# A change to a kernel

A Trainium2 kernel in raw Bass. Each change is traced through the code before it is run; then its result is given, and at the end why.

## The inputs

From the reference program:

~~~python
D_MODEL = 1024
BATCH = 1
SEQ = 1024
DEPTH = 1
D_MIX = D_MODEL
HEAD_DIM = 128
GM_HEADS = 4
GM_WIDTH = GM_HEADS * HEAD_DIM
GM_CHUNK = 128
DN_HEADS = 4
DN_DK = 128
DN_DV = 128
DN_KEY = DN_HEADS * DN_DK
DN_VAL = DN_HEADS * DN_DV
DN_CHUNK = 64
CONV_W = 4
D_IN = 2 * GM_WIDTH + 2 * DN_KEY + 2 * DN_VAL + 2 * DN_HEADS
N_EXPERTS = 32
TOP_K = 4
D_FF = D_MODEL
SWIGLU_LIMIT = 7.0
SWIGLU_ALPHA = 1.702
MOE_BLOCK = 128
EPS = 1e-6
kernel_name = "hymba_gmlp_gdn_moe_layer"
_drawn_inputs = setup_inputs
def setup_inputs(seed: int = 0) -> dict:
    key = jax.random.key(seed)
    ks = jax.random.split(key, 20)
    f32 = jnp.float32
    nrm = lambda k, shape, scale: jax.random.normal(k, shape, f32) * scale
    gain = lambda k, shape: 1.0 + 0.02 * jax.random.normal(k, shape, f32)
    dt = jnp.exp(jax.random.uniform(ks[8], (DEPTH, DN_HEADS), f32, np.log(1e-3), np.log(1e-1)))
    return {
        "x": nrm(ks[0], (BATCH, SEQ, D_MODEL), 1.0),
        "norm_mix_g": gain(ks[1], (DEPTH, D_MODEL)),
        "w_in": nrm(ks[2], (DEPTH, D_MODEL, D_IN), D_MODEL ** -0.5),
        "gm_norm_g": gain(ks[3], (DEPTH, GM_HEADS, HEAD_DIM)),
        "gm_ws": nrm(ks[4], (DEPTH, GM_HEADS, GM_CHUNK, GM_CHUNK), GM_CHUNK ** -0.5),
        "gm_bs": gain(ks[5], (DEPTH, GM_HEADS, GM_CHUNK)),
        "dn_conv_w": nrm(ks[6], (DEPTH, CONV_W, 3 * DN_KEY), CONV_W ** -0.5),
        "dn_a_log": jnp.log(jax.random.uniform(ks[7], (DEPTH, DN_HEADS), f32, 1.0, 16.0)),
        "dn_dt_bias": dt + jnp.log(-jnp.expm1(-dt)),
        "dn_norm_g": gain(ks[9], (DEPTH, DN_DV)),
        "w_out": nrm(ks[10], (DEPTH, D_MIX, D_MODEL), D_MIX ** -0.5),
        "norm_ffn_g": gain(ks[11], (DEPTH, D_MODEL)),
        "router_w": nrm(ks[12], (DEPTH, D_MODEL, N_EXPERTS), D_MODEL ** -0.5),
        "router_b": nrm(ks[13], (DEPTH, N_EXPERTS), 0.01),
        "exp_w_gu": nrm(ks[14], (DEPTH, N_EXPERTS, D_MODEL, 2 * D_FF), D_MODEL ** -0.5),
        "exp_b_gu": nrm(ks[15], (DEPTH, N_EXPERTS, 2 * D_FF), 0.01),
        "exp_w_down": nrm(ks[16], (DEPTH, N_EXPERTS, D_FF, D_MODEL), D_FF ** -0.5),
        "exp_b_down": nrm(ks[17], (DEPTH, N_EXPERTS, D_MODEL), 0.01),
        "final_norm_g": gain(ks[18], (D_MODEL,)),
    }
def setup_inputs(seed=0):
    import zlib
    import numpy as np
    out = dict(_drawn_inputs(seed))
    spreads = {}
    factors = {'gm_norm_g': 2.924, 'exp_b_gu': 8.0, 'exp_b_down': 8.0, 'final_norm_g': 2.9}
    for name, (base, spread) in spreads.items():
        noise = np.random.default_rng([zlib.crc32(name.encode()), seed]).standard_normal(out[name].shape)
        drawn = base * np.exp(spread * noise) if base else spread * noise
        out[name] = __import__('jax').numpy.asarray(drawn.astype(out[name].dtype))
    for name, factor in factors.items():
        out[name] = (out[name] * factor).astype(out[name].dtype)
    return out
~~~

## The kernel

This version passes the check below. Parts that the changes do not touch are left out, as marked.

~~~python
import concourse.bass as bass
from concourse import mybir
from contextlib import ExitStack, contextmanager
D, SEQ, P = 1024, 1024, 128
KT, TT = D // P, SEQ // P
H, W = 4, 512
NE, TOPK, F = 32, 4, 1024
CONV = 4
EPS = 1e-6
LIMIT, ALPHA = 7.0, 1.702
CAP = 256
WIDTHS = (224, 204, 196, 184, 176, 168, 164, 160, 156, 152, 148, 144, 140, 136, 132) + (128,) * 17
TILES = tuple(-(-w // P) for w in WIDTHS)
WIDE = sum(n == 2 for n in TILES)
assert len(WIDTHS) == NE and max(WIDTHS) <= CAP and all(n == 2 for n in TILES[:WIDE])
NMORE = SEQ * TOPK // CAP + NE
STRIDE = SEQ + CAP
U0, V0, Q0, Z0, A0 = 0, W, 2 * W, 5 * W, 6 * W
LROWS = NE * STRIDE
HROWS = SEQ + CAP
T_ANY, T_MAIN, T_MORE = 0, 1, 1 + NE
# ... lines 22 to 26 left out
C_BLK = C_WIDTH + NE
C_HALF, C_EPS = C_BLK + NMORE, C_BLK + NMORE + 1
C_PART = C_EPS + 1
NCST = C_PART + 1
def program(nc, x, norm_mix_g, w_in, gm_norm_g, gm_ws, gm_bs, dn_conv_w, dn_a_log, dn_dt_bias,
# ... lines 32 to 35 left out
    ds = bass.ds
    ctx = ExitStack()
    with ctx:
# ... lines 39 to 41 left out
        def S(name, slot=None):
            key = name if slot is None else f"{name}_{slot}"
            if key not in sems:
                sems[key] = nc.alloc_semaphore(name=key)
            return sems[key]
        cst = sb("cst", [P, NCST])
        ident, tri, ones = cst[:, 0:128], cst[:, 128:256], cst[:, 256:384]
        m0t = cst[:, C_M0T:C_M0T + 128]
        iota_e, width_r = cst[:, C_IOTA:C_IOTA + NE], cst[:, C_WIDTH:C_WIDTH + NE]
        iota_b = cst[:, C_BLK:C_BLK + NMORE]
        def level(l):
            return cst[:, C_LV + 128 * l:C_LV + 128 * (l + 1)]
# ... lines 54 to 62 left out
        NV = CONV * 12 + KT + H + KT
        vT = sb("vT", [P, NV])
        conv_T, mixg_T, bs_T, ffng_T = vT[:, 0:48], vT[:, 48:56], vT[:, 56:60], vT[:, 60:68]
# ... lines 66 to 68 left out
        wsT = sb("wsT", [P, H, P])
# ... lines 70 to 81 left out
        arena = sb("arena", [P, AW])
        used = [0]
        def cut(cols, at=None):
            a = used[0] if at is None else at
            if at is None:
                used[0] += cols
            assert a + cols <= AW, (a, cols)
            return arena[:, a:a + cols]
        def r3(ap, n):
            return ap.rearrange("p (a b) -> p a b", a=n)
        wout = r3(cut(8192), KT)
        mix0 = used[0]
        gm = r3(cut(4096), TT)
        zs = r3(cut(4096), TT)
        big0 = used[0]
        wuvz = r3(cut(KT * 1544), KT)
        qkvT = r3(cut(KT * 1536, big0), 12)
        work0 = used[0]
        yT = r3(cut(8192), KT)
        wq = [r3(cut(2048), KT) for _ in range(2)]
        tmp0 = used[0]
        xn = [cut(1024) for _ in range(2)]
        gv, vsq, vn, gu, gt = [cut(512) for _ in range(5)]
        mixer_end = used[0]
        xr = cut(8192, 0).rearrange("p (t c) -> p t c", t=TT)
        vec_raw = cut(128, mix0 + 5120)
        bgu_raw = r3(cut(512, mix0 + 5248), 4)
        bd_raw = r3(cut(256, mix0 + 5760), 2)
# ... lines 110 to 116 stand in the diff
        mixT = [r3(cut(1024), KT) for _ in range(2)]
        xh = [cut(1024) for _ in range(2)]
        egl = [small[:, 0:4], small[:, 4:8]]
        oss = [small[:, 8:12], small[:, 12:16]]
# ... lines 121 to 134 left out
        wslot = [r3(cut(4096), KT) for _ in range(6)]
# ... lines 136 to 139 left out
        xin = r3(cut(2048), 2)
        xT = r3(cut(2048), KT)
        hT = r3(cut(2048), KT)
        yv = r3(cut(2048), KT)
        yt = r3(cut(2048), 2)
# ... lines 145 to 151 left out
        def bank(n):
            return ps[:, n, :]
# ... lines 154 to 161 left out
        w_in_v = w_in[0].rearrange("(k p) n -> p k n", p=P)
        gu_v = exp_w_gu[0].rearrange("e (k p) (g n) -> e p k g n", p=P, g=2)
        dn_v = exp_w_down[0].rearrange("e (k p) n -> e p k n", p=P)
        def mean_eps(cell, n):
            return nc.vector.tensor_scalar(cell, cell, 1.0 / n, EPS, ALU.mult, ALU.add)
        def rsqrt(cell):
            return nc.gpsimd.tensor_tensor(cell, cell, cst[:, C_HALF:C_HALF + 1].broadcast_to([P, cell.shape[1]]), ALU.pow)
# ... lines 169 to 171 left out
        def _(sp):
            def load_x(t):
                sp.dma_start(xr[:, t, :], x[0, t * P:(t + 1) * P, :]).then_inc(S("x_in", t), 16)
            sp.dma_start(cst[:, 0:C_LV], consts[:, 0:C_LV]).then_inc(S("ident_in"), 16)
# ... lines 176 to 181 left out
            sp.dma_start(cst[:, C_IOTA:NCST], consts[:, C_IOTA:NCST]).then_inc(S("cst_in"), 16)
            for hf in range(2):
                sp.dma_start(wuvz[:, 4 * hf:4 * hf + 4, 0:384], w_in_v[:, 4 * hf:4 * hf + 4, V0:V0 + 384]).then_inc(S("wv_in", hf), 16)
            sp.dma_start(wuvz[:, :, 384:512], w_in_v[:, :, V0 + 384:V0 + W]).then_inc(S("wu_in"), 16)
            sp.dma_start(wuvz[:, :, 512:768], w_in_v[:, :, U0:U0 + 256]).then_inc(S("wu_in"), 16)
# ... lines 187 to 192 left out
            sp.dma_start(wuvz[:, :, 768:1024], w_in_v[:, :, U0 + 256:U0 + W]).then_inc(S("wz_in"), 16)
            sp.dma_start(wuvz[:, :, 1024:1152], w_in_v[:, :, Z0:Z0 + 128]).then_inc(S("wz_in"), 16)
            sp.dma_start(wuvz[:, :, 1152:1544], w_in_v[:, :, Z0 + 128:Z0 + W + 2 * H]).then_inc(S("wab_in"), 16)
# ... lines 196 to 198 left out
            sp.dma_start(cst[:, C_LV:C_IOTA], consts[:, C_LV:C_IOTA]).then_inc(S("levels_in"), 16)
# ... lines 200 to 202 left out
            sp.dma_start(dtb[:], dn_dt_bias[0].partition_broadcast(P)).then_inc(p, 16)
            sp.dma_start(rb[:], router_b[0].partition_broadcast(P)).then_inc(p, 16)
            sp.dma_start(fin_g[:], final_norm_g.partition_broadcast(P)).then_inc(p, 16)
            sp.dma_start(ids_f[:].rearrange("p t j c -> p (t j c)"), tok_rows).then_inc(p, 16)
# ... lines 207 to 216 stand in the diff
            pool.wait_ge(S("cst_in"), 16)
            def x_root(t):
                cell = small[:, 20 + t % 4:21 + t % 4]
                pool.wait_ge(S("x_var"), t + 1)
                rsqrt(cell).then_inc(S("x_rs"), 1)
            x_root(0)
            pool.wait_ge(S("gmg_in"), 16)
            for t in range(TT):
                if t + 1 < TT:
                    x_root(t + 1)
                pool.wait_ge(S("v_var"), t + 1)
                rsqrt(small[:, 16:20]).then_inc(S("v_rs"), 1)
                pool.wait_ge(S("v_rs"), t + 1)
                v.tensor_tensor(heads(vsq), heads(gv), over_cols(small[:, 16:20]), ALU.mult).then_inc(S("vn_a"), 1)
# ... lines 231 to 249 stand in the diff
            pool.wait_ge(S("state_zero"), 1)
        @block.scalar
        def _(act):
            a = nc.scalar
            def x_square(t):
# ... lines 255 to 257 left out
                a.activation(xn[t % 2], xr[:, t, :], ACT.Square, accum_out=small[:, 20 + t % 4:21 + t % 4]).then_inc(S("x_ss"), 1)
            x_square(0)
            for t in range(TT):
# ... lines 261 to 264 left out
                a.activation(gv, flat[:, 2 * 512 + 128:3 * 512 + 128], ACT.Gelu).then_inc(S("gv"), 1)
                act.wait_ge(S("gv"), t + 1)
                a.activation(vsq, gv, ACT.Square).then_inc(S("vsq"), 1)
                act.wait_ge(S("u_proj"), t + 1)
                act.wait_ge(S("gu_free"), t + 1)
                a.activation(gu.rearrange("p (a b) -> p a b", a=2), ps[:, 3:5, 128:384], ACT.Gelu).then_inc(S("gu"), 1)
                act.wait_ge(S("z_proj"), t + 1)
                a.activation(zs[:, t, :], flat[:, 4 * 512 + 384:5 * 512 + 384], ACT.Silu).then_inc(S("z_silu"), 1)
            def decay_exps():
                act.wait_ge(S("ga_y"), 1)
                a.activation(bx_all[:], g_all[:], ACT.Abs)
                a.activation(small[:, 24:28], alog[:], ACT.Exp)
                act.drain()
                a.activation(bx_all[:], bx_all[:], ACT.Exp, scale=-1.0)
                a.activation(be_all[:], ab[:, :, H:2 * H], ACT.Exp, scale=-1.0)
                act.drain()
                a.activation(bx_all[:], bx_all[:], ACT.Ln, bias=1.0)
# ... lines 282 to 320 stand in the diff
            pe.wait_ge(S("ident_in"), 16)
            pe.wait_ge(S("ps_zero"), 1)
            pe.wait_ge(S("vec_in"), 16 * 4)
            t_.transpose(ps[:, 3, 0:NV], vec_raw[0:NV, :], ident[0:NV, 0:NV]).then_inc(S("vec_T"), 1)
            def parameters():
                pe.wait_ge(S("par_in"), 16 * 3)
                for q in range(2):
                    t_.transpose(ps[:, 4, q * P:(q + 1) * P], bd_raw[:, q, :], ident)
                for q in range(4):
                    t_.transpose(ps[:, 5, q * P:(q + 1) * P], bgu_raw[:, q, :], ident)
                for h in range(H):
                    last = t_.transpose(ps[:, 6, h * P:(h + 1) * P], ws_raw[:, h, :], ident)
                last.then_inc(S("par_T"), 1)
            def x_columns(t):
                pe.wait_ge(S("xn"), t + 1)
                for hf in range(2):
                    q = 2 * t + hf
                    if q >= 3:
                        pe.wait_ge(S("xT_free"), q - 2)
# ... lines 340 to 345 stand in the diff
                for n, (bk, to, c0, width) in enumerate(PIECES):
                    if t == 0 and n == 1:
                        pe.wait_ge(S("vec_done"), 1)
# ... lines 349 to 354 left out
                    if t:
                        if n < 2:
                            pe.wait_ge(S("gv"), t)
                        if n == 1 or n == 2:
                            pe.wait_ge(S("gu"), t)
                        if n >= 2:
                            pe.wait_ge(S("z_silu"), t)
                        if n == 3:
                            pe.wait_ge(S("ab_sb"), t)
                    for k in range(KT):
                        if n == 0 and k % 4 == 0:
                            pe.wait_ge(S("wv_in", k // 4), 16)
                        last = t_.matmul(bank(bk)[:, to:to + width], yT[:, k, t * P:(t + 1) * P], wuvz[:, k, c0:c0 + width],
                                         start=(k == 0), stop=(k == KT - 1))
                    last.then_inc(S(("v_half", "v_proj", "u_proj", "z_proj")[n]), 1)
                    if n == 1 and t + 1 < TT:
# ... lines 371 to 407 stand in the diff
            v.memset(ps[:], 0.0).then_inc(S("ps_zero"), 1)
            dve.wait_ge(S("vec_T"), 1)
            v.tensor_copy(vT[:], ps[:, 3, 0:NV])
            dve.drain()
            for n in ("gv_free", "gu_free", "gt_free", "vn_free", "vec_done"):
                dve.sem_inc(S(n), 1)
            def parameters():
# ... lines 415 to 417 left out
                v.tensor_tensor(wsT[:], heads(bank(6)), over_heads(tri), ALU.mult)
                dve.drain()
                dve.sem_inc(S("par_done"), 1)
            def x_scale(t):
                cell = small[:, 20 + t % 4:21 + t % 4]
                dve.wait_ge(S("x_ss"), t + 1)
                mean_eps(cell, D).then_inc(S("x_var"), 1)
                dve.wait_ge(S("x_rs"), t + 1)
                v.tensor_scalar(xn[t % 2], xr[:, t, :], cell, None, ALU.mult).then_inc(S("xn"), 1)
            def x_out(t):
                for hf in range(2):
                    q = 2 * t + hf
# ... lines 430 to 435 stand in the diff
                if t + 1 < TT:
                    x_scale(t + 1)
# ... lines 438 to 443 stand in the diff
                mean_eps(small[:, 16:20], P).then_inc(S("v_var"), 1)
                dve.wait_ge(S("z_silu"), t + 1)
                v.tensor_copy(ab[:, t, :], bank(5)[:, 384:392]).then_inc(S("ab_sb"), 1)
                dve.wait_ge(S("gate_ps"), t + 1)
                v.tensor_tensor(heads(gt), heads(bank(6)), over_cols(bs_T), ALU.add)
                dve.drain()
                dve.wait_ge(S("gu"), t + 1)
                v.tensor_tensor(gm[:, t, :], gt, gu, ALU.mult).then_inc(S("gate_done"), 1)
# ... lines 452 to 461 stand in the diff
                v.tensor_tensor(g_all[:], ab[:, :, 0:H], dtb[:].unsqueeze(1).broadcast_to([P, TT, H]), ALU.add)
                dve.drain()
                dve.sem_inc(S("ga_y"), 1)
                dve.wait_ge(S("ga_exp"), 1)
                v.tensor_scalar(g_all[:], g_all[:], 0.0, None, ALU.max)
                v.tensor_scalar(be_all[:], be_all[:], 1.0, None, ALU.add)
                v.tensor_scalar(small[:, 24:28], small[:, 24:28], -1.0, None, ALU.mult)
                dve.drain()
                v.tensor_tensor(g_all[:], g_all[:], bx_all[:], ALU.add)
# ... lines 471 to 503 stand in the diff
            dve.wait_ge(S("gates_done"), 1)
        projections.close()
        nc.clear_and_free_semaphores(list(sems.values()))
# ... lines 507 to 511 left out
        def cols(c):
            return slice(c * P, (c + 1) * P)
        def h_cols(c):
            return qkvT[:, 0:KT, cols(c)]
        @block.sync
        def _(sp):
# ... lines 518 to 523 left out
            sp.dma_start(h_dram[SEQ:HROWS, :], pad_zeros).then_inc(S("list_pad"), 16)
            sp.dma_start(h2_dram[SEQ:HROWS, :], pad_zeros).then_inc(S("list_pad"), 16)
# ... lines 526 to 545 left out
        def _(pool):
            v = nc.gpsimd
            def start(i):
                for s in (range(2) if i == 0 else (1, 0)):
# ... lines 550 to 553 left out
                    v.tensor_tensor(heads(QD[s]), heads(QD[s]), qkvT[:, 0:4, cols(c)], ALU.mult).then_inc(S("QD", s), 1)
            def first_u(i):
                for s in range(2):
# ... lines 557 to 559 left out
                    v.tensor_tensor(heads(Um[s]), over_heads(ident), heads(Um[s]), ALU.subtract).then_inc(S("U0", s), 1)
# ... lines 561 to 607 left out
        def _(act):
            a = nc.scalar
            def start(i):
                for s in (range(2) if i == 0 else (1, 0)):
# ... lines 612 to 615 left out
                    a.activation(egl[s], heads(bank(b0))[:, :, P - 1], ACT.Exp).then_inc(S("egl", s), 1)
                    a.activation(QD[s], bank(b0), ACT.Exp).then_inc(S("EB", s), 1)
                    act.wait_ge(S("dD", s), i + 1)
                    a.activation(EV[s], EV[s], ACT.Exp).then_inc(S("E_exp", s), 1)
# ... lines 620 to 624 left out
            def hT_copy(i, s, banks=(1, 5)):
                act.wait_ge(S("hT_ps", s), i + 1)
                for half, bk in enumerate(banks):
                    last = a.activation(h_cols(2 * i + s)[:, 4 * half:4 * half + 4, :], heads(bank(bk)), ACT.Copy)
                last.then_inc(S("hT_sb", s), 1)
            def logits(i, s):
                act.wait_ge(S("lg_ps", s), i + 1)
                act.wait_ge(S("h_rs", s), i + 1)
                a.activation(lg[s], bank(4 * s + 1)[:, 0:NE], ACT.Copy, scale=small[:, 28 + s:29 + s]).then_inc(S("lg_sb", s), 1)
            def h_norm(i, s):
                act.wait_ge(S("h_rs", s), i + 1)
                a.activation(mixT[s].rearrange("p a b -> p (a b)"), xh[s], ACT.Copy, scale=small[:, 28 + s:29 + s]
                             ).then_inc(S("h2_ready", s), 1)
            def gate_exp(i, s):
                act.wait_ge(S("rel", s), i + 1)
                a.activation(gx[s][:, 0:TOPK], gx[s][:, 0:TOPK], ACT.Exp, accum_out=gx[s][:, TOPK:TOPK + 1]).then_inc(S("rel_exp", s), 1)
            def finish(i):
# ... lines 642 to 644 left out
                for s in range(2):
                    act.wait_ge(S("vt", s), i + 1)
                    for h in range(H):
                        last = a.activation(vb[s][:, h * P:(h + 1) * P], bank(4 * s + 3)[:, h * P:(h + 1) * P], ACT.Copy,
                                            scale=be_all[:, 2 * i + s, h:h + 1])
                    last.then_inc(S("vb", s), 1)
                for s in range(2):
                    act.wait_ge(S("kt", s), i + 1)
                    for h in range(H):
                        last = a.activation(kbg[s][:, h * P:(h + 1) * P], bank(4 * s)[:, h * P:(h + 1) * P], ACT.Copy,
                                            scale=bx_all[:, 2 * i + s, h:h + 1])
                    last.then_inc(S("kbg", s), 1)
                for l in range(2, LEVELS):
                    for s in range(2):
                        act.wait_ge(S("TU", s), 5 * i + l - 1)
                        a.activation(Um[s], bank(4 * s), ACT.Copy).then_inc(S("Uc", s), 1)
# ... lines 661 to 667 left out
                for s in range(2):
                    act.wait_ge(S("wT", s), i + 1)
                    a.activation(nW[s], bank(4 * s + 3), ACT.Copy, scale=-1.0).then_inc(S("nwT", s), 1)
                for s in range(2):
                    act.wait_ge(S("vnew", s), i + 1)
                    a.activation(EV[s], bank(4 * s), ACT.Copy).then_inc(S("vn_sb", s), 1)
# ... lines 674 to 693 left out
        def _(pe):
            t_ = nc.tensor
# ... lines 696 to 722 left out
            def ranks(i, s):
                pe.wait_ge(S("mask", s), i + 1)
                t_.matmul(bank(4 * s)[:, 0:NE], tri, msk[s], start=True, stop=True)
                t_.matmul(bank(4 * s)[:, NE:2 * NE], ones, msk[s], start=True, stop=True).then_inc(S("rank_ps", s), 1)
# ... lines 727 to 887 left out
            t_.matmul(bank(7)[:, 0:NE], ones[0:NE, :], by_rank, start=True, stop=True).then_inc(S("order_ps"), 1)
        @block.vector
        def _(dve):
# ... lines 891 to 907 left out
            def chunk(i):
                for s in range(2):
# ... lines 910 to 914 left out
                    v.tensor_tensor(heads(Tm[s]), heads(Tm[s]), over_heads(ident), ALU.add).then_inc(S("Tl", s), 1)
# ... lines 916 to 918 left out
                for l in range(1, LEVELS):
# ... lines 920 to 922 left out
                    for s in range(2):
# ... lines 924 to 928 left out
                        if l < LEVELS - 1:
                            dve.wait_ge(S("TP", s), 5 * i + l)
                            v.tensor_tensor(Tm[s], Tm[s], bank(b0 + 3), ALU.subtract).then_inc(S("Tl", s), 1)
                        else:
                            dve.wait_ge(S("PU", s), i + 1)
                            v.tensor_tensor(Um[s], Um[s], bank(b0), ALU.subtract).then_inc(S("Ul", s), 1)
# ... lines 935 to 968 left out
            def best_four(i, s):
# ... lines 970 to 974 left out
                v.tensor_scalar(gx[s][:, 0:TOPK], best[s][:, 0:TOPK], best[s][:, 0:1], None, ALU.subtract).then_inc(S("rel", s), 1)
# ... lines 976 to 982 left out
                v.tensor_reduce(msk[s], oh[s].rearrange("p j e -> p e j"), AX.X, ALU.add).then_inc(S("mask", s), 1)
            def rows_of(i, s):
# ... lines 985 to 1001 left out
                dve.sem_inc(S("dest", s), 1)
# ... lines 1003 to 1051 left out
        def each_more(eng, first, last):
            left = eng.value_load(tab[0:1, T_ANY:T_ANY + 1], min_val=0, max_val=CAP)
# ... lines 1054 to 1060 left out
        LAST = NE - 1
# ... lines 1062 to 1125 left out
        def _(pool):
            v = nc.gpsimd
            def gather(to, lrow, b, tiles):
# ... lines 1129 to 1131 left out
                pool.sem_inc(S("gathering"), 1)
                for j in range(tiles):
                    pool.indirect_dma_start(xin[:, j, :], None, h2_dram,
                                            bass.IndirectOffsetOnAxis(ap=to[:, j, 0:1], axis=0)).then_inc(S("xin", j), 16)
# ... lines 1136 to 1138 left out
            def scatter(rows, b, n):
                pool.wait_ge(S("yt"), b + 1)
                pool.sem_inc(S("scattering"), 1)
                for j in range(-(-n // P)):
                    p = min(P, n - j * P)
                    pool.indirect_dma_start(h_dram, bass.IndirectOffsetOnAxis(ap=rows[0:p, j, 0:1], axis=0),
                                            yt[0:p, j, :], None, compute_op=ALU.add).then_inc(S("y_out"), 16)
# ... lines 1146 to 1186 left out
            pool.indirect_dma_start(out[0], bass.IndirectOffsetOnAxis(ap=last_rows[:, 0, 0:1], axis=0), yt[:, 0, :], None,
                                    bounds_check=SEQ - 1, oob_is_err=False).then_inc(S("last_out"), 16)
# ... lines 1189 to 1196 left out
            def all_again():
                pool.sem_inc(S("exp_end"), 1)
                for q in range(2):
                    tile_roots(q, 1)
            with each_more(pool, last_sums, all_again) as i:
# ... lines 1202 to 1206 left out
                pool.sem_inc(S("more_stored"), 1)
        @block.scalar
        def _(act):
            a = nc.scalar
            def sigmoid(b, n, between=lambda m: None):
                for m in range(8):
                    act.wait_ge(S("gmn", m % 2), 4 * b + m // 2 + 1)
                    a.activation(sg[m % 2][:, 0:n], gmn[m % 2][:, 0:n], ACT.Sigmoid, scale=ALPHA).then_inc(S("sg", m % 2), 1)
# ... lines 1215 to 1223 left out
            def evict(wide, n, bias):
                for d in range(8):
                    act.wait_ge(S("down", d % 2), 4 * wide + d // 2 + 1)
                    if d % 4 == 3:
                        act.sem_inc(S("w_used", 4 + d // 4), 1)
                    if d == 7:
                        act.sem_inc(S("hT_free"), 1)
                    a.activation(yv[:, d, 0:n], bank(6 + d % 2)[:, 0:n], ACT.Identity, bias=bias[:, 16 + d:17 + d]
                                 ).then_inc(S("yv"), 1)
            for r in range(NE):
# ... lines 1234 to 1238 left out
                else:
                    for q in range(2):
                        act.wait_ge(S("yt_ps", q), tiles_to(r + 1))
                        act.sem_inc(S("w_used", 4 + q), 1)
                        if r == LAST:
                            act.wait_ge(S("last_h"), q + 1)
                            half = slice(512 * q, 512 * (q + 1))
                            a.activation(hj[:, half], yt[:, 1, half], ACT.Square, accum_out=small[:, 40 + q:41 + q]
                                         ).then_inc(S("l_ss"), 1)
                    act.sem_inc(S("hT_free"), 1)
            act.wait_ge(S("more_ready"), 1)
            def all_again():
                act.sem_inc(S("exp_end"), 1)
# ... lines 1252 to 1258 left out
        def _(pe):
            t_ = nc.tensor
            for g in range(6):
                pe.sem_inc(S("w_used", g), 1)
            pe.sem_inc(S("hT_free"), 1)
# ... lines 1264 to 1335 left out
            with each_more(pe, lambda: None, lambda: pe.sem_inc(S("exp_end"), 1)) as i:
# ... lines 1337 to 1344 left out
        def _(dve):
# ... lines 1346 to 1349 left out
            for m in range(4):
                dve.sem_inc(S("gu_bank", m), 1)
            for r in range(2):
                dve.sem_inc(S("tr_bank", r), 1)
            dve.sem_inc(S("banks_free"), 1)
            def plan_more():
# ... lines 1356 to 1414 left out
                dve.sem_inc(S("more_ready"), 1)
            def rows_in(before, tiles):
# ... lines 1417 to 1421 left out
                dve.sem_inc(S("xin_free"), 1)
            def rows_out(j, before, of):
                for r in range(2):
                    dve.wait_ge(S("yt_ps", r), before + (j + 1))
                    v.tensor_scalar(yt[:, j, 512 * r:512 * (r + 1)], bank(6 + r), of[:, j, 1:2], None, ALU.mult).then_inc(S("tr_bank", r), 1)
# ... lines 1427 to 1430 left out
            def clamps(b, n, of, between):
                for m in range(8):
                    r = m % 2
                    dve.wait_ge(S("gu_ps", m % 4), 2 * b + m // 4 + 1)
                    if m % 2 == 1:
                        dve.sem_inc(S("w_used", m // 2), 1)
                    if m >= 2:
                        dve.wait_ge(S("hT"), 8 * b + m - 1)
                    v.tensor_scalar(gmn[r][:, 0:n], bank(m % 4)[:, 0:n], of[:, m:m + 1], LIMIT, ALU.add, ALU.min).then_inc(S("gmn", r), 1)
                    v.tensor_scalar(umn[r][:, 0:n], bank(m % 4)[:, CAP:CAP + n], of[:, 8 + m:9 + m], LIMIT, ALU.add, ALU.min)
                    dve.drain()
                    dve.sem_inc(S("gu_bank", m % 4), 1)
# ... lines 1443 to 1445 left out
                    dve.sem_inc(S("um", r), 1)
                    between(m)
            def rows_out_narrow(r):
                dve.wait_ge(S("y_out"), 16 * tiles_to(r))
                dve.wait_ge(S("bd_in", r % 2), 16 * ((r - WIDE) // 2 + 1))
                for q in range(2):
                    half = yt[:, 0, 512 * q:512 * (q + 1)]
                    dve.wait_ge(S("yt_ps", q), tiles_to(r + 1))
                    v.tensor_tensor(half, bank(6 + q), bd_row[r % 2][:, 512 * q:512 * (q + 1)], ALU.add).then_inc(S("tr_bank", q), 1)
# ... lines 1455 to 1495 left out
            gate = rec[LAST % 3][:, 0, 1:2]
            def last_half(q):
                half = slice(512 * q, 512 * (q + 1))
# ... lines 1499 to 1586 left out
~~~

## The check

Each version is built for the chip and then run in the instruction-level simulator with its race detector on. The run must end, and the outputs must be finite and agree with the reference within bounds. A version can fail by a data race, a semaphore race, a deadlock, NaN or inf, wrong values, a read of memory that it has not written, or a refusal by the build. The simulator fills memory that was never written with NaN and refuses most reads of bytes that still belong to an earlier tile. The race detector takes semaphore waits and drains, with what follows from them, as order. Queue order serves between TensorE's matmuls and transposes, except in the row-tile case below; on another engine it does not order a compute instruction's write after an earlier compute instruction's read, whatever the distance. It also counts as data races, when nothing orders them, two engines on one PSUM bank and 32-partition quadrant, reads included; two matmuls from different row tiles of one tiling mode into one bank and quadrant; and two Pool instructions in which different Q7 cores both read or both write the same 16 partitions, the cores being counted from each operand's start partition. A wait on an engine's compute instruction covers its earlier compute instructions. Most reads of SBUF or PSUM bytes last written under another tensor's name are refused, padding included.

## Change 1, to the kernel above

~~~diff
--- before.py
+++ after.py
@@ -110,7 +110,14 @@
         ws_raw = r3(cut(512, mix0 + 6016), H)
         cb = [cut(CONV - 1 + SEQ, tmp0 + 1028 * s) for s in range(2)]
         cacc = [cut(1024, tmp0 + 2056 + 1024 * s) for s in range(2)]
-        usq = cut(8192, 0).rearrange("p (u c) -> p u c", u=2 * KT)
+        HALF, KH = SEQ // 2, KT // 2
+        tB = [r3(cut(2048, 2048 * n), KH) for n in range(3)]
+        usq = [r3(cut(1024, 6144 + 1024 * s), 2) for s in range(2)]
+        sA = [r3(cut(512, big0 + 1024 * 11), KH), r3(cut(512, big0 + 1024 * 11 + 512), KH), r3(cut(512, big0 + 1024 * 10 + 512), KH)]
+        def w_part(u, k, s):
+            return wq[u % 2][:, KH * k:KH * (k + 1), P * s:P * (s + 1)]
+        def y_part(k, half):
+            return yT[:, KH * k:KH * (k + 1), HALF * half:HALF * (half + 1)]
         used[0] = work0
         Pm, nW, EV, QD, LT, AT, Tm, Um, kbg, ke, vb = [[cut(512) for _ in range(2)] for _ in range(11)]
         Sm = cut(512)
@@ -207,10 +214,9 @@
             sp.dma_start(rw[:], router_w[0].rearrange("(k p) e -> p k e", p=P)).then_inc(p, 16)
             for u in range(2):
                 sp.dma_start(wq[u], w_in_v[:, :, Q0 + 256 * u:Q0 + 256 * (u + 1)]).then_inc(S("wq_in", u), 16)
-            with sp.Fori(1, 3) as i:
-                for s in range(2):
-                    sp.wait_ge(S("wq_used", s), i)
-                    sp.dma_start(wq[s], w_in_v[:, :, ds(512 * i + (256 * s + Q0), 256)]).then_inc(S("wq_in", s), 16)
+            for u in range(2, 6):
+                sp.wait_ge(S("prod"), 7 * (u - 1))
+                sp.dma_start(wq[u % 2], w_in_v[:, :, Q0 + 256 * u:Q0 + 256 * (u + 1)]).then_inc(S("wq_in", u % 2), 16)
         @block.gpsimd
         def _(pool):
             v = nc.gpsimd
@@ -231,19 +237,43 @@
                 pool.wait_ge(S("vn_a"), t + 1)
                 pool.wait_ge(S("vn_free"), t + 1)
                 v.tensor_tensor(vn, vsq, gmg[:], ALU.mult).then_inc(S("vn"), 1)
+            def weight_sums(u):
+                a11, a12, a21, a22 = w_part(u, 0, 0), w_part(u, 1, 0), w_part(u, 0, 1), w_part(u, 1, 1)
+                pool.wait_ge(S("wq_in", u % 2), 16 * (u // 2) + 16)
+                if u:
+                    pool.wait_ge(S("prod"), 7 * u - 2)
+                v.tensor_tensor(sA[0], a21, a22, ALU.add).then_inc(S("sum"), 1)
+                pool.wait_ge(S("sum"), 4 * u + 1)
+                v.tensor_tensor(sA[1], sA[0], a11, ALU.subtract).then_inc(S("sum"), 1)
+                v.tensor_tensor(a21, a11, a21, ALU.subtract).then_inc(S("sum"), 1)
+                pool.wait_ge(S("sum"), 4 * u + 2)
+                if u:
+                    pool.wait_ge(S("prod"), 7 * u)
+                v.tensor_tensor(sA[2], a12, sA[1], ALU.subtract).then_inc(S("sum"), 1)
+            def squares(c):
+                s, u = c % 2, c // 2
+                if u:
+                    pool.wait_ge(S("unit", s), u)
+                for hf in range(2):
+                    pool.wait_ge(S("silu", s), u + 1 if s else 2 * u + hf + 1)
+                    cell = qkvT[:, c, 512 * hf:512 * (hf + 1)]
+                    v.tensor_tensor(usq[s][:, hf, :], cell, cell, ALU.mult).then_inc(S("usq", s), 1)
+            pool.wait_ge(S("z_proj"), TT)
+            pool.wait_ge(S("xn"), TT)
+            weight_sums(0)
             pool.wait_ge(S("late_in"), 16 * 7)
             pool.wait_ge(S("vec_done"), 1)
             v.tensor_tensor(rw[:], rw[:], over_cols(ffng_T, NE), ALU.mult).then_inc(S("rw_gain"), 1)
             pool.wait_ge(S("z_silu"), 8)
             v.tensor_tensor(zs.rearrange("p t (h c) -> p (t h) c", h=H), zs.rearrange("p t (h c) -> p (t h) c", h=H),
                             over_heads(dng[:], TT * H), ALU.mult).then_inc(S("z_gain"), 1)
-            pool.wait_ge(S("xn"), TT)
-            for c in range(KT):
-                pool.wait_ge(S("silu", c % 2), c // 2 + 1)
-                for hf in range(2):
-                    cell = qkvT[:, c, 512 * hf:512 * (hf + 1)]
-                    v.tensor_tensor(usq[:, 2 * c + hf, :], cell, cell, ALU.mult).then_inc(S("usq"), 1)
-            pool.wait_ge(S("silu", 0), 6)
+            for u in range(6):
+                if u + 1 < 6:
+                    weight_sums(u + 1)
+                if u < 4:
+                    squares(2 * u + 1)
+                    squares(2 * u)
+            pool.wait_ge(S("silu", 0), 12)
             pool.wait_ge(S("silu", 1), 6)
             v.memset(Sm, 0.0).then_inc(S("state_zero"), 1)
             pool.wait_ge(S("z_gain"), 1)
@@ -282,39 +312,43 @@
                 act.drain()
                 act.sem_inc(S("ga_exp"), 1)
             def norm_roots(c):
+                s, u = c % 2, c // 2
                 for hf in range(2):
-                    act.wait_ge(S("uss", c % 2), c - c % 2 + hf + 1)
-                    a.activation(usq[:, 2 * c + hf, :], bank(4 + 2 * (c % 2) + hf), ACT.Ln, bias=cst[:, C_EPS:C_EPS + 1]
-                                 ).then_inc(S("uss_log", c % 2), 1)
+                    act.wait_ge(S("uss", hf), 2 * u + 1 + (1 - s))
+                    a.activation(usq[s][:, hf, :], bank(6 + hf), ACT.Ln, bias=cst[:, C_EPS:C_EPS + 1]
+                                 ).then_inc(S("uss_log", hf), 1)
                 act.drain()
                 for hf in range(2):
-                    a.activation(usq[:, 2 * c + hf, :], usq[:, 2 * c + hf, :], ACT.Exp, scale=-0.5).then_inc(S("urs"), 1)
+                    last = a.activation(usq[s][:, hf, :], usq[s][:, hf, :], ACT.Exp, scale=-0.5)
+                last.then_inc(S("urs", s), 1)
+            def silu_half(u, hf):
+                act.wait_ge(S("cacc", 0), 2 * u + hf + 1)
+                half = slice(512 * hf, 512 * (hf + 1))
+                a.activation(qkvT[:, 2 * u, half], cacc[0][:, half], ACT.Silu).then_inc(S("silu", 0), 1)
+            def silu_second(u):
+                act.wait_ge(S("cacc", 1), u + 1)
+                a.activation(qkvT[:, 2 * u + 1, :], cacc[1], ACT.Silu).then_inc(S("silu", 1), 1)
             act.wait_ge(S("gate_done"), 8)
-            act.wait_ge(S("pad_zero"), 1)
-            for c in range(12):
-                s = c % 2
-                for hf in range(2):
-                    act.wait_ge(S(f"qkv_proj{hf}", s), c // 2 + 1)
-                    a.activation(cb[s][:, CONV - 1 + 512 * hf:CONV - 1 + 512 * (hf + 1)], bank(2 * s + hf), ACT.Copy
-                                 ).then_inc(S("cb", s), 1)
-                if s:
-                    act.sem_inc(S("wq_used", c // 2 % 2), 1)
-                if 1 <= c <= KT:
-                    norm_roots(c - 1)
-                if c == 11:
-                    for hf in range(2):
-                        act.wait_ge(S("cacc", s), c // 2 + hf + 1)
-                        last = a.activation(qkvT[:, c, 512 * hf:512 * (hf + 1)], cacc[s][:, 512 * hf:512 * (hf + 1)], ACT.Silu)
-                    last.then_inc(S("silu", s), 1)
+            for u in range(6):
+                if u:
+                    silu_second(u - 1)
+                act.wait_ge(S("prod"), 7 * u + 1)
+                a.activation(cb[1][:, CONV - 1:CONV - 1 + 512], bank(7 * u % 6), ACT.Copy).then_inc(S("p1_sb"), 1)
+                if u == 0:
+                    decay_exps()
                 else:
-                    act.wait_ge(S("cacc", s), c // 2 + 1)
-                    a.activation(qkvT[:, c, :], cacc[s], ACT.Silu).then_inc(S("silu", s), 1)
-                if c == 0:
-                    decay_exps()
-                if c == 10:
+                    silu_half(u - 1, 1)
+                if 1 <= u <= 4:
+                    norm_roots(2 * u - 1)
+                silu_half(u, 0)
+                if 1 <= u <= 4:
+                    norm_roots(2 * u - 2)
+                if u == 5:
                     act.wait_ge(S("gc_ready"), 1)
                     a.activation(sub_all[:], g_all[:], ACT.Exp)
                     a.activation(bx_all[:], gc_all[:], ACT.Exp).then_inc(S("ga_egc"), 1)
+            silu_second(5)
+            silu_half(5, 1)
         @block.tensor
         def _(pe):
             t_ = nc.tensor
@@ -340,6 +374,13 @@
                     for k in range(4):
                         last = t_.transpose(bank((0, 1, 7)[q % 3])[:, k * P:(k + 1) * P], xn[t % 2][:, (4 * hf + k) * P:(4 * hf + k + 1) * P], ident)
                     last.then_inc(S("xT"), 1)
+            def gate(t):
+                pe.wait_ge(S("vn"), t + 1)
+                pe.wait_ge(S("gt_free"), t + 1)
+                for h in range(H):
+                    last = t_.matmul(bank(6)[:, h * P:(h + 1) * P], wsT[:, h, :], vn[:, h * P:(h + 1) * P],
+                                     start=True, stop=True)
+                last.then_inc(S("gate_ps"), 1)
             x_columns(0)
             for t in range(TT):
                 pe.wait_ge(S("xT_free"), 2 * t + 2)
@@ -371,37 +412,61 @@
                         x_columns(t + 1)
                     if t == 0 and n == 0:
                         parameters()
-                pe.wait_ge(S("vn"), t + 1)
-                pe.wait_ge(S("gt_free"), t + 1)
-                for h in range(H):
-                    last = t_.matmul(bank(6)[:, h * P:(h + 1) * P], wsT[:, h, :], vn[:, h * P:(h + 1) * P],
-                                     start=True, stop=True)
-                last.then_inc(S("gate_ps"), 1)
-            pe.wait_ge(S("gu"), TT)
-            pe.wait_ge(S("z_silu"), TT)
-            pe.wait_ge(S("ab_sb"), TT)
-            for c in range(12):
-                s, w = c % 2, c // 2 % 2
-                if s == 0:
-                    pe.wait_ge(S("wq_in", w), 16 * (c // 4) + 16)
-                if c >= 2:
-                    pe.wait_ge(S("cb", s), c - s)
+                if t + 1 < TT:
+                    gate(t)
+            def product(u, p, left, right):
+                to = bank((7 * u + p) % 6)
+                for k in range(KH):
+                    last = t_.matmul(to, left[:, k, :], right[:, k, :], start=(k == 0), stop=(k == KH - 1))
+                last.then_inc(S("prod"), 1)
+                return last
+            def square_sums(c):
+                s, u = c % 2, c // 2
                 for hf in range(2):
-                    for k in range(KT):
-                        last = t_.matmul(bank(2 * s + hf), wq[w][:, k, s * P:(s + 1) * P],
-                                         yT[:, k, 512 * hf:512 * (hf + 1)], start=(k == 0), stop=(k == KT - 1))
-                    last.then_inc(S(f"qkv_proj{hf}", s), 1)
-                if 1 <= c <= KT:
-                    n, o = c - 1, (c - 1) % 2
-                    pe.wait_ge(S("usq"), 2 * n + 2)
-                    if n >= 2:
-                        pe.wait_ge(S("uss_log", o), n - o)
-                    for hf in range(2):
-                        t_.matmul(bank(4 + 2 * o + hf), ones, usq[:, 2 * n + hf, :], start=True, stop=True).then_inc(S("uss", o), 1)
-                if c == KT + 1:
+                    pe.wait_ge(S("usq", s), 2 * u + hf + 1)
+                    if c != 1:
+                        pe.wait_ge(S("uss_log", hf), 2 * u + (1 - s))
+                    t_.matmul(bank(6 + hf), ones, usq[s][:, hf, :], start=True, stop=True).then_inc(S("uss", hf), 1)
+            for u in range(6):
+                pe.wait_ge(S("wq_in", u % 2), 16 * (u // 2) + 16)
+                if u:
+                    pe.wait_ge(S("p_add"), 7 * u - 6)
+                product(u, 0, w_part(u, 0, 0), y_part(0, 0))
+                if u:
+                    pe.wait_ge(S("p_add"), 7 * u - 5)
+                product(u, 1, w_part(u, 1, 0), y_part(1, 0))
+                if u == 0:
+                    gate(TT - 1)
+                    pe.wait_ge(S("gv"), TT)
+                    pe.wait_ge(S("gu"), TT)
+                    pe.wait_ge(S("z_silu"), TT)
+                    pe.wait_ge(S("ab_sb"), TT)
+                    pe.wait_ge(S("t_sums"), 4)
+                else:
+                    pe.wait_ge(S("p_add"), 7 * u - 4)
+                if 1 <= u <= 4:
+                    square_sums(2 * u - 1)
+                if u == 5:
                     pe.wait_ge(S("g_ready"), 1)
-                    pe.wait_ge(S("uss_log", 1), KT)
+                    pe.wait_ge(S("uss_log", 0), 8)
                     t_.matmul(bank(6)[:, 0:TT * H], tri, g_all[:].rearrange("p t h -> p (t h)"), start=True, stop=True).then_inc(S("gc_ps"), 1)
+                pe.wait_ge(S("sum"), 4 * u + 2)
+                product(u, 2, sA[1], tB[1])
+                if u:
+                    pe.wait_ge(S("p_add"), 7 * u - 1)
+                else:
+                    pe.wait_ge(S("t_sums"), 5)
+                pe.wait_ge(S("sum"), 4 * u + 3)
+                product(u, 3, w_part(u, 0, 1), y_part(0, 1))
+                if 1 <= u <= 4:
+                    square_sums(2 * u - 2)
+                product(u, 4, sA[0], tB[0])
+                if u:
+                    pe.wait_ge(S("p_add"), 7 * u)
+                product(u, 5, w_part(u, 1, 1), tB[2])
+                pe.wait_ge(S("sum"), 4 * u + 4)
+                pe.wait_ge(S("p1_sb"), u + 1)
+                product(u, 6, sA[2], y_part(1, 1))
         @block.vector
         def _(dve):
             v = nc.vector
@@ -430,6 +495,15 @@
                     dve.wait_ge(S("xT"), q + 1)
                     v.tensor_tensor(yT[:, 4 * hf:4 * hf + 4, t * P:(t + 1) * P], heads(bank((0, 1, 7)[q % 3])),
                                     over_cols(mixg_T[:, 4 * hf:4 * hf + 4]), ALU.mult).then_inc(S("xT_free"), 1)
+            def column_sums(t):
+                at = slice((t - TT // 2) * P, (t - TT // 2 + 1) * P)
+                b11, b12, b21, b22 = y_part(0, 0)[:, :, at], y_part(0, 1)[:, :, at], y_part(1, 0)[:, :, at], y_part(1, 1)[:, :, at]
+                dve.drain()
+                v.tensor_tensor(tB[0][:, :, at], b12, b11, ALU.subtract)
+                dve.drain()
+                v.tensor_tensor(tB[1][:, :, at], b22, tB[0][:, :, at], ALU.subtract)
+                dve.drain()
+                v.tensor_tensor(tB[2][:, :, at], tB[1][:, :, at], b21, ALU.subtract).then_inc(S("t_sums"), 1)
             x_scale(0)
             x_out(0)
             for t in range(TT):
@@ -438,6 +512,8 @@
                     x_out(t + 1)
                 if t == 0:
                     parameters()
+                if t >= TT // 2:
+                    column_sums(t)
                 dve.wait_ge(S("vsq"), t + 1)
                 v.tensor_reduce(small[:, 16:20], heads(vsq), AX.X, ALU.add)
                 dve.drain()
@@ -452,10 +528,11 @@
                 dve.drain()
                 for n in ("gv_free", "gu_free", "gt_free", "vn_free"):
                     dve.sem_inc(S(n), 1)
+            dve.wait_ge(S("z_proj"), TT)
+            v.tensor_tensor(y_part(0, 1), y_part(1, 1), y_part(0, 1), ALU.subtract).then_inc(S("t_sums"), 1)
             for s in range(2):
                 v.memset(cb[s][:, 0:CONV - 1], 0.0)
             dve.drain()
-            dve.sem_inc(S("pad_zero"), 1)
             def decays():
                 dve.wait_ge(S("levels_in"), 16)
                 dve.wait_ge(S("late_in"), 16 * 7)
@@ -471,33 +548,57 @@
                 v.reciprocal(be_all[:], be_all[:])
                 dve.drain()
                 v.tensor_tensor(g_all[:], g_all[:], small[:, 24:28].unsqueeze(1).broadcast_to([P, TT, H]), ALU.mult).then_inc(S("g_ready"), 1)
-            def conv(c):
+            def conv(c, to, n):
                 s = c % 2
-                if c >= 2:
-                    dve.wait_ge(S("silu", s), c // 2)
-                for to, n in ((0, SEQ),) if c < 11 else ((0, 512), (512, 512)):
-                    dve.wait_ge(S("cb", s), c - s + (1 if to + n < SEQ else 2))
-                    acc = cacc[s][:, to:to + n]
-                    v.tensor_scalar(acc, cb[s][:, to:to + n], conv_T[:, c:c + 1], None, ALU.mult)
-                    for j in range(1, CONV):
-                        dve.drain()
-                        last = v.scalar_tensor_tensor(acc, cb[s][:, to + j:to + j + n], conv_T[:, 12 * j + c:12 * j + c + 1],
-                                                      acc, ALU.mult, ALU.add)
-                    last.then_inc(S("cacc", s), 1)
+                dve.drain()
+                acc = cacc[s][:, to:to + n]
+                v.tensor_scalar(acc, cb[s][:, to:to + n], conv_T[:, c:c + 1], None, ALU.mult)
+                for j in range(1, CONV):
+                    dve.drain()
+                    last = v.scalar_tensor_tensor(acc, cb[s][:, to + j:to + j + n], conv_T[:, 12 * j + c:12 * j + c + 1],
+                                                  acc, ALU.mult, ALU.add)
+                last.then_inc(S("cacc", s), 1)
             def normalise(c):
+                s, u = c % 2, c // 2
+                dve.wait_ge(S("urs", s), u + 1)
                 for hf in range(2):
-                    dve.wait_ge(S("urs"), 2 * c + hf + 1)
                     cell = qkvT[:, c, 512 * hf:512 * (hf + 1)]
-                    v.scalar_tensor_tensor(cell, cell, P ** -0.5 if c < H else 1.0, usq[:, 2 * c + hf, :], ALU.mult, ALU.mult)
-            for c in range(12):
-                conv(c)
-                if c == 0:
+                    last = v.scalar_tensor_tensor(cell, cell, P ** -0.5 if c < H else 1.0, usq[s][:, hf, :], ALU.mult, ALU.mult)
+                last.then_inc(S("unit", s), 1)
+            lo, hi = slice(CONV - 1, CONV - 1 + 512), slice(CONV - 1 + 512, CONV - 1 + 1024)
+            def combine(u, p, to, of, op=ALU.add):
+                dve.wait_ge(S("prod"), 7 * u + p + 1)
+                v.tensor_tensor(to, of, bank((7 * u + p) % 6), op).then_inc(S("p_add"), 1)
+            for u in range(6):
+                first, second = cb[0], cb[1]
+                dve.wait_ge(S("p1_sb"), u + 1)
+                combine(u, 1, first[:, lo], second[:, lo])
+                if u == 0:
                     decays()
-                if 1 <= c <= KT:
-                    normalise(c - 1)
-                if c == 10:
+                else:
+                    dve.wait_ge(S("silu", 0), 2 * u - 1)
+                conv(2 * u, 0, 512)
+                combine(u, 2, first[:, hi], second[:, lo])
+                dve.drain()
+                combine(u, 3, second[:, hi], first[:, hi])
+                if 1 <= u <= 4:
+                    normalise(2 * u - 1)
+                if u == 5:
                     dve.wait_ge(S("gc_ps"), 1)
                     v.tensor_copy(gc_all[:].rearrange("p t h -> p (t h)"), bank(6)[:, 0:TT * H]).then_inc(S("gc_ready"), 1)
+                dve.drain()
+                combine(u, 4, first[:, hi], first[:, hi])
+                combine(u, 5, second[:, lo], second[:, hi], ALU.subtract)
+                combine(u, 4, second[:, hi], second[:, hi])
+                if u:
+                    dve.wait_ge(S("silu", 1), u)
+                conv(2 * u + 1, 0, SEQ)
+                combine(u, 6, first[:, hi], first[:, hi])
+                if u:
+                    dve.wait_ge(S("silu", 0), 2 * u)
+                conv(2 * u, 512, 512)
+                if 1 <= u <= 4:
+                    normalise(2 * u - 2)
             dve.wait_ge(S("ga_egc"), 1)
             v.scalar_tensor_tensor(sub_all[:], sub_all[:], -1.0, be_all[:], ALU.mult, ALU.mult)
             v.tensor_tensor(bx_all[:], bx_all[:], be_all[:], ALU.mult).then_inc(S("gates_done"), 1)
~~~

### Trace

1. Hunks in order.
- Layout: `usq` becomes two slots at 6144; `tB` takes arena columns 0–6143; `sA` takes parts of the qkvT region (chunks 10 and 11).
- Sync: weight loads wait on `prod`.
- Pool: `weight_sums`, `squares`; semaphores `sum`, `usq_s`, `unit_s`.
- ACT: `norm_roots` on banks 6/7, half silus, `p1_sb`.
- PE: `gate` split out; seven products per u in bank `(7 * u + p) % 6`; `square_sums`.
- DVE: `column_sums`, an in-place change of a yT quarter, `conv` by range, `combine` with `p_add`.

2. Algebra. With S1=a21+a22, S2=S1-a11, S3=a11-a21 (in place), S4=a12-S2, and T1=b12-b11, T2=b22-T1, T4=T2-b21, T3=b22-b12 (in place), the products are P1, P2, S2T2, S3T3, S1T1, a22T4, S4b22. The combines give c11=p0+p1, then p0+p2, then +p3; c12 adds p4 and p6; c21 subtracts p5; c22 adds p4. This is the Winograd form. Values are right.

3. Product banks. Product n reuses the bank of n-6. For u=1, p0 (bank 1) follows p1 of u=0 and waits p_add 1; p1 waits 2; p2 waits 3; p3 (bank 4) follows the twice-read p4, whose second read is the sixth `p_add`, and waits `7 * u - 1` = 6; p4 follows p5 (fifth), already covered; p5 waits 7; p6 reuses its own p0 bank and waits p1_sb. For u=0, banks 2–5 wait `gv`, `gu`, `z_silu`, `ab_sb` at TT before p2, while banks 0 and 1 sit behind `xT_free` 16. No two engines meet in one of these banks.

4. Banks 6 and 7. `square_sums(1)` skips the `uss_log` wait, but `usq` follows silu, which follows cacc on DVE, which follows its gate read. Later ones wait `uss_log`: c=0 waits 1, c=3 waits 2, c=6 waits 7. The gc matmul waits `uss_log` 0 at 8, the full count. Ordered.

5. Does the new arena reuse hit xr? `column_sums(4)` writes columns 0–6143, xr tiles 0–5. DVE runs `x_scale(5)` earlier in trip 4 and ACT's square of tile 5 was waited through `x_ss`; a drain precedes. Tiles 6 and 7 become usq only after `xn` reaches TT. yT's quarter changes only after `z_proj` TT, so PE is done with its old value; p3 waits t_sums 5. Safe.

6. Deadlock? u=0: Pool finishes four sums with no prod wait; PE runs p0, p1, gate(7), which lets DVE finish trip 7 and reach t_sums 5; p2–p6 proceed. weight_sums(1) needs prod 5, then 7. In u=1, PE's square_sums(1) needs silu 1 of u=0, which ACT does first; square_sums(0) needs `uss_log` 1 from norm_roots(1), which precedes `silu_half(1, 0)`. normalise(1) comes after combine 3. In u=5 only the gc chain is added, and it stands before p2 on PE. No cycle appears.

7. Refill of wq. For u=2, Sync waits prod 7; p6 waited sum 4, so Pool's last read of `a12` is covered. No race there.

8. What about the tail of sA's region? qkvT chunk 11 spans big0+11264 to big0+12288. sA[0] is its first half, sA[1] its second; sA[2] is the second half of chunk 10. At u=5:
- Pool's last sum, `v.tensor_tensor(sA[2], a12, sA[1], ALU.subtract)`, reads sA[1] and raises `sum` to 24.
- PE waits 22 before p2, 23 before p3, and 24 (`4 * u + 4`) only before p6.
- DVE runs `conv(2*u+1, 0, SEQ)`, which is conv(11), before `combine(u, 6, …)`, so `cacc_1` reaches 6 on products up to p5.
- ACT's `silu_second(5)` waits `cacc_1` 6 and writes all of chunk 11, sA[1] included.

Does any chain carry sum 24 to ACT by then? A wait on sum 23 covers Pool's earlier instructions, not the one after. The `silu_1` wait, `gc_ps`, `uss_log` and `unit` all derive from chunks 0–9 or from earlier sums; Pool's squares end with weight_sums(4). The only waiter on 24 is PE before p6, later than everything ACT needs. So Pool's read of sA[1] and ACT's write to it are unordered: a data race. PE's own reads of sA[0] and sA[1], p4 and p2, are covered by prod. `silu_half(5, 1)`, which overwrites sA[2], follows combine 6 and closes.

9. DVE's own neighbours. Conv of first lo then combine 2 on first hi: conv reads indices 0–514, hi begins at 515, disjoint. combine 2 then 3 is separated by `dve.drain()`, and another drain stands before combine 4. Then come:
`combine(u, 5, second[:, lo], second[:, hi], ALU.subtract)`
`combine(u, 4, second[:, hi], second[:, hi])`
The first reads second hi; the second writes it. Between them stands only `dve.wait_ge(S("prod"), 7 * u + p + 1)` with p=4, a PE count already passed. There is no drain and no wait on `p_add`. The check states that queue order outside TensorE does not order a write after an earlier read. At u=0 this is already an unordered write after read on cb[1] columns 515–1026, and it repeats in all six trips. On the Trainium skill's VectorE page, the pipeline flush between operations is called a start gap and no visibility fence.

10. The remaining pairs. combine 6 in place on first hi comes after conv's drains. The ACT refill of second lo follows `silu_second(u - 1)`, which waited cacc_1 = u, so conv's reads are done. `normalise` and the next squares are tied through `unit`. Operands are SBUF with one PSUM input on DVE, and Pool touches SBUF only; nothing for the build to refuse.

11. Weighing. Algebra, banks and waits for progress hold. Two unordered pairs remain on every schedule: combine 5's read against combine 4's second write of cb[1] hi, first met at u=0, and Pool's last read of sA[1] against ACT's silu of chunk 11 at u=5. The values would probably come out right, yet the race detector should object, at the cb[1] pair first. The forecast is a data race.

Verdict before the run: it fails with a data race (chance of passing: 5 in 100).

### Result

The version failed with a data race.

~~~text
RaceCondition: Single-core race (core 0)
WRITE(arena) without proper synchronization with prior op READ(arena) which is Pool instruction #79, but this WRITE is only synchronized with Pool instructions through #78.
Prior Instruction I-267 :  PL TensorTensor wait:S[prod]>=35 out=[dt.float32@arena_set+27136:[[45632, 128], [1, 512]]] in=[dt.float32@arena_set+40000:[[45632, 128], [256, 4], [1, 128]], dt.float32@arena_set+28160:[[45632, 128], [1, 512]]] op=AluOpType.subtract  update:S[sum]++1
Current Instruction I-492 : ACT Activation wait:S[cacc_1]>=6 out=[dt.float32@arena_set+27648:[[45632, 128], [1, 1024]]] in=[dt.float32@arena_set+44104:[[45632, 128], [1, 1024]], 0, 1, 0] func=ActivationFunctionType.Silu  update:S[silu_1]++1
~~~

## Trying a fix

Step 8 found this fault. Pool #79, I-267, is the last sum of `weight_sums(5)`, reading `sA[1]` at byte 28160 and raising `sum` to 24. ACT's I-492 is `silu_second(5)`, writing 27648 onward after `cacc_1` 6, synchronized only through #78. ACT needs `sum` 24. Step 9's cb[1] pair gets a drain.

~~~diff
--- before.py
+++ after.py
@@ -348,4 +348,5 @@
                     a.activation(sub_all[:], g_all[:], ACT.Exp)
                     a.activation(bx_all[:], gc_all[:], ACT.Exp).then_inc(S("ga_egc"), 1)
+            act.wait_ge(S("sum"), 24)
             silu_second(5)
             silu_half(5, 1)
@@ -590,4 +591,5 @@
                 combine(u, 4, first[:, hi], first[:, hi])
                 combine(u, 5, second[:, lo], second[:, hi], ALU.subtract)
+                dve.drain()
                 combine(u, 4, second[:, hi], second[:, hi])
                 if u:
~~~

`sum` ends at 24 and only Pool raises it, so the wait covers the last read of `sA[1]` and no later increment can disturb it. Pool reaches 24 after `prod` 35, the end of product u=4, so ACT's wait closes no cycle. `silu_half(5, 1)` already follows p6 and needs nothing. The drain moves no count. The risk left is a fault in a later block that this stop hid, which the traced overlaps do not suggest. Chance of passing: 88 in 100.

The patched version passed the check.

The run confirms the wait for `sum` 24; the patched version was not run on a chip. The patch cures the fault, but the drain adds more order than this check needs: the failing run had passed all six cb[1] pairs. No run tested the drain alone. The wait gives up an overlap, Pool's last sum against ACT's silu of chunk 11. "`sA[1]` at byte 28160" is false: 28160 is an fp32 column.

## Why change 1 failed

The rule is the check's: only waits and drains, with what follows from them, order two engines, and a wait on a count covers nothing later than the instruction that raised it. The Trainium skill's architecture overview says the same of the chip: engines run independently, and unsynchronised access to one memory is a real hazard. Before the change no scratch lay in chunk 11, and Pool had no weight sums to read there.

The trace in hindsight. Step 8 decided it, and its counts 22, 23 and 24 recount correctly. Step 11 is false in ranking: "the race detector should object, at the cb[1] pair first". The reported write waits `cacc_1` 6, and the last of the six cb[1] pairs stands before the conv that raises that count, so all six had run with no objection. Step 11's "Two unordered pairs remain on every schedule" and step 9's "At u=0 this is already an unordered write after read" are therefore not borne out by this check, and the printed lines do not show why, given the stated rule. The patched version puts a drain there, so its pass says nothing of the pair without one, and neither run settles anything about the chip. Step 5's "`column_sums(4)` writes columns 0–6143" is also false: that call writes a quarter of them, 128 of every 512, and the calls of trips 4 to 7 together write them all. Its conclusion stands. The banks, `p_add` counts and progress in steps 3 to 7 recount correctly, and the pass settles those doubts for the simulator.

To carry over. When scratch is placed in a region that a later stage fills, check every trip in which that stage writes the region, here the last: look for a chain of waits from each remaining reader's completion to the engine that overwrites it. A wait on the count before, where a compute instruction raised it, covers that instruction and the compute instructions before it on its engine, but not the final reader.
